# A change to a kernel

A Trainium2 kernel in raw Bass. Each change is traced through the code before it is run; then its result is given, and at the end why.

## The inputs

From the reference program:

~~~python
D_MODEL = 1024
BATCH = 1
SEQ = 512
DEPTH = 1
MEM_LEN = 256
RET_HEADS = 4
RET_HEAD_DIM = 128
RET_WIDTH = RET_HEADS * RET_HEAD_DIM
DIFF_HEADS = 4
DIFF_HALF_DIM = 64
DIFF_V_DIM = 2 * DIFF_HALF_DIM
DIFF_WIDTH = DIFF_HEADS * DIFF_V_DIM
MIX_WIDTH = RET_WIDTH + DIFF_WIDTH
IN_COLS = 4 * RET_WIDTH + 3 * DIFF_WIDTH
MEM_HEADS = 4
MEM_HEAD_DIM = D_MODEL // MEM_HEADS
D_FF = 2816
CHUNK = 128
Q_BLOCK = 128
EPS = 1e-6
NEG_BIG = -1e30
NEG_INF = -1e30
BIG = 1e30
NSA_HEADS = 16
NSA_GROUPS = 4
NSA_HPG = NSA_HEADS // NSA_GROUPS
NSA_DH = 64
NSA_SCALE = NSA_DH ** -0.5
CMP_BLOCK = 32
CMP_STRIDE = 16
CMP_HIDDEN = 128
SEL_BLOCK = 64
SEL_TOPK = 16
N_LOCAL_FORCED = 2
WINDOW = 512
SEL_QBLOCK = 32
WIN_QBLOCK = 128
ML_HEADS = 4
ML_DH = 128
ML_CHUNK = 64
CONV_WIDTH = 4
MEM_DH = 128
MEM_SCALE = MEM_DH ** -0.5
D_FF_2 = -(-8 * D_MODEL // (3 * 256)) * 256
N_BRANCH = 3
NSA_Q = NSA_HEADS * NSA_DH
NSA_KV = NSA_GROUPS * NSA_DH
ML_W = ML_HEADS * ML_DH
def setup_inputs(seed=0):
    out = dict(first_inputs(seed))
    for name, value in second_inputs(seed + 1).items():
        if name != "x":
            out[name + "_2"] = value
    return out
def setup_inputs(seed=0):
    import zlib
    import numpy as np
    out = dict(_drawn_inputs(seed))
    spreads = {}
    factors = {'norm_ffn1': 3.304,
     'ret_norm': 5.545,
     'diff_q_norm': 4.184,
     'diff_k_norm': 4.155,
     'diff_norm': 3.497,
     'norm_mem_q': 8.0,
     'norm_mem_kv': 8.0,
     'mem_q_norm': 8.0,
     'mem_k_norm': 8.0,
     'norm_ffn2': 6.054,
     'cmp_pe_k_2': 64.0,
     'ml_conv_b_2': 28.545,
     'g_mem_2': 5.377,
     'cmp_w1_k_2': 5.018,
     'cmp_w2_k_2': 5.064,
     'cmp_pe_v_2': 8.0,
     'ml_head_g_2': 8.0}
    for name, (base, spread) in spreads.items():
        noise = np.random.default_rng([zlib.crc32(name.encode()), seed]).standard_normal(out[name].shape)
        drawn = base * np.exp(spread * noise) if base else spread * noise
        out[name] = __import__('jax').numpy.asarray(drawn.astype(out[name].dtype))
    for name, factor in factors.items():
        out[name] = (out[name] * factor).astype(out[name].dtype)
    return out
~~~

## The kernel

This version passes the check below. Parts that the changes do not touch are left out, as marked.

~~~python
from contextlib import ExitStack, contextmanager
import numpy as np
import concourse.bass as bass
from concourse import mybir
F32 = mybir.dt.float32
ACT = mybir.ActivationFunctionType
ALU = mybir.AluOpType
AX = mybir.AxisListType
P = 128
D = 1024
T = 512
M = 256
KD = D // P
TT = T // P
MT = M // P
FF = 2816
KF = FF // P
KH = KF // 2
EPS = 1e-6
NEG = -1e30
HEADS = 4
CMP_L, CMP_S, CMP_N = 32, 16, 31
GROUPS = 4
LAM_INIT = 0.2
SLOTS = 6
G_FFN1, G_MIX, G_MEMQ, G_MEMKV, G_FFN2, G_OUT, G_PRE2, G_MEM2, G_POST2, G_PREF2, G_POSTF2 = range(0, 88, 8)
C_RET, C_DQ, C_DK, C_DN = 88, 89, 90, 91
C_MQ, C_MK = 92, 94
C_LAM = 96
C_HEAD = 100
C_HEADN = 11
C_GATEB = C_HEAD + HEADS * C_HEADN
C_PE = C_GATEB + 8
NPAR = C_PE + CMP_L
K_ID, K_ONE, K_BLK = 0, 128, 256
K_BASE = 384
K_CAUS = 0
K_CAUST = 512
K_CUM = 1024
K_CADD = 1536
K_CMUL = K_CADD + TT * CMP_N
K_SEL = K_CMUL + TT * CMP_N
NTAB = K_SEL + HEADS * P
NORM = dict(stats=1, free3=1, rcp=1, rinv=1, hs=KD)
SQUARES = dict(squares=KD, sums=KD, cleared=1)
CLEAR = dict(cleared=1)
RESCALE = dict(stats=1, free3=1, rcp=1, rinv=1, xs=KD, squares=KD, sums=KD, cleared=1)
FFN_UP = dict(products=4, free0=2, free1=2)
FFN_DOWN = dict(products=4, xs=2, squares=2, sums=2)
FFN_DOWN_Z = dict(products=4, free0=1, free1=1, squares=2, sums=2)
OUT_X = dict(products=4, xs=4, squares=4, sums=4)
OUT_Z = dict(products=4, free0=2, free1=2, squares=4, sums=4)
ADD_Z = dict(stats=1, free3=1, rcp=1, rinv=1, dve=KD, xs=KD, squares=KD, sums=KD, cleared=1)
ADD_Z_LAST = dict(stats=1, free3=1, rcp=1, rinv=1, dve=KD, xs=KD)
MEM_NORM = dict(stats=1, free3=1, rcp=1, rinv=1, mems=1)
RET = dict(products=4, free0=2, free1=1, free2=1, strips=1, scores=4, free4=2, free5=2, outs=1, free7=1,
           stats=2, free3=2, sqs=1, rcp=1, rinv=1, dve=1, cats=1)
LAM = dict(stats=1, free3=1, dve=3)
DIFF = dict(products=3, free0=1, free1=1, free2=1, strips=1, stats=3, free3=3, sqs=3, rcp=3, rinv=3,
            scores=8, free4=4, free5=4, negmax=8, exps=8, dve=16, probs=4, turned=4, free6=4,
            outs=1, free7=1, cats=1)
MEM1 = dict(products=6, free0=2, free1=2, free2=1, stats=2, free3=2, sqs=2, rcp=2, rinv=2, qks=4,
            scores=4, free4=2, free5=2, negmax=4, exps=4, dve=4, probs=4, turned=4, free6=4,
            outs=2, free7=2)
NJ = 32
NSA_PRE = dict(stats=1, free3=1, turned=1, free6=1)
NSA = dict(products=5, free0=2, free1=2, free2=1, heads=1, twins=1, stats=2, free3=2,
           scores=8 + NJ, free4=4 + NJ // 2, free5=4 + NJ // 2, cmps=4, negmax=NJ, exps=4 + NJ,
           dve=20 + NJ, probs=4 + NJ, turned=2 + 4 + NJ, free6=2 + 4 + NJ, outs=2, free7=2)
GATES = dict(gates=1, acts=5, free2=1, dve=4, stats=2, free3=2, turned=1, free6=1)
SPREAD = dict(scores=8, free4=4, free5=4)
ML = dict(products=4, free0=2, free1=1, free2=1, heads=1, dve=15, convs=2, exps=4, scores=4, free4=2,
          free5=2, outs=1, turned=1, free6=1, free7=1, sqs=1, stats=1, free3=1, rcp=1, rinv=1, cats=1)
MEM2 = dict(products=3, free0=1, free1=1, free2=1, scores=4, free4=2, free5=2, negmax=4, exps=4,
            dve=4, probs=4, turned=4, free6=4, outs=1, free7=1)
MERGE = dict(products=6, free0=3, free1=3, dve=2)
STREAM = [
# ... lines 78 to 86 left out
    def __init__(self):
        self.base = {**{f"free{b}": 1 for b in range(8)}, "cats": 1, "xs": 1}
        self.turn, self.events = None, {}
    def at(self, name, more=0):
        value = self.base.get(name, 0) + more
        if self.turn is not None and self.events.get(name, 0):
            value = self.turn * self.events[name] + value
        return value
    def past(self, events, turns=1):
        for name, k in events.items():
            self.base[name] = self.base.get(name, 0) + k * turns
        for slot in range(SLOTS):
            if slot in range(events.get("products", 0)):
                self.base[f"loads{slot}"] = self.base.get(f"loads{slot}", 0) + turns
    @contextmanager
    def turns(self, engine, turns, events):
        with engine.Fori(0, turns) as i:
            self.turn = i
            self.events = {**events, **{f"loads{s}": 1 for s in range(events["products"])}}
            yield i
        self.turn, self.events = None, {}
        self.past(events, turns)
def build(nc, xT, memT, mem2T, par, con, tab, headtab, w8, w11, w4, gatew, cmpw1, cmpw2, outT):
    with ExitStack() as ctx:
        def sb(name, *shape):
            return ctx.enter_context(nc.sbuf_tensor(name, [P, *shape], F32))
        def sem(name):
            return ctx.enter_context(nc.semaphore(name))
        bank = [ctx.enter_context(nc.psum_tensor(f"bank{b}", [P, 512], F32)) for b in range(8)]
# ... lines 116 to 121 left out
        params = sb("params", NPAR)
# ... lines 123 to 127 left out
        sq = sb("sq", 2, T)
        sqh = sb("sqh", 2, T)
        var = sb("var", T)
        rc = sb("rc", T)
        rinv = sb("rinv", T)
        silu = sb("silu", 3, T)
        qs = sb("qs", 2, T)
        ks = sb("ks", 2, T)
        vs = sb("vs", T)
        PT = sb("PT", TT, T)
        sc = sb("sc", 2, T)
        ex = sb("ex", 3, T)
        strip = sb("strip", T)
        lanes = sb("lanes", 64)
# ... lines 142 to 153 left out
        o_sb = sb("o_sb", 2, T)
# ... lines 155 to 164 left out
        le = lanes[:, 16:18]
        lprod = lanes[:, 18:20]
        maxs = lanes[:, 20:22]
        cmx, csum, cgate = lanes[:, 24:28], lanes[:, 28:32], lanes[:, 32:36]
        x_loaded = sem("x_loaded")
        params_loaded = sem("params_loaded")
        consts_loaded = sem("consts_loaded")
# ... lines 172 to 175 left out
        strips = sem("head_strip_loaded")
        twins = sem("key_twins_copied")
        stored = sem("stored")
        free = [sem(f"bank{b}_free") for b in range(8)]
        products = sem("panel_products")
        stats = sem("sums_over_partitions")
        scores = sem("scores_made")
        turned = sem("probs_turned")
        outs = sem("attention_out")
        gates_made = sem("gates_made")
        rcp = sem("reciprocal_mean_square")
        hs = sem("h_tiles")
        xs = sem("x_tiles")
        negmaxs = sem("negated_maxima")
        probs = sem("probabilities")
        cmps = sem("shifted_compressed_scores")
        cats = sem("head_outputs")
        mems = sem("memory_normed")
        qks = sem("queries_keys_normed")
        dves = sem("vector_steps")
        rinvs = sem("inverse_rms")
        squares = sem("squares")
        sqs = sem("head_squares")
# ... lines 199 to 201 left out
        sums = sem("square_sums")
        cleared = sem("sum_cleared")
        heads = sem("head_tables")
        zeros_set = sem("zeros_set")
        block = ctx.enter_context(nc.Block())
        @block.sync
        def _(sp):
            n = Counts()
            panel = {8: 0, KH: 0, 4: 0}
            source = {8: w8, KH: w11, 4: w4}
            before = 4
            for phase, (turns, events, ktiles) in enumerate(STREAM):
                c = len(ktiles)
                per = {k: ktiles.count(k) for k in set(ktiles)}
                first = 0
                if phase == 0:
                    for j in range(c):
                        sp.dma_start(slot[j][:, 0:8, :], w8[j]).then_inc(loaded[j], 16)
                    n.past(events)
                    panel[8] += c
                    first = 1
                with n.turns(sp, turns - first, events) as i:
                    for j, k in enumerate(ktiles):
                        sp.wait_ge(products, n.at("products", j + 1 - min(c, before)))
                        at = panel[k] + ktiles[:j].count(k) + i * per[k]
                        src = source[k][bass.ds(at, 1)].rearrange("a p k c -> p (a k) c")
                        sp.dma_start(slot[j][:, 0:k, :], src).then_inc(loaded[j], 16)
                for k in per:
                    panel[k] += per[k] * (turns - first)
                before = c
            n.past(ADD_Z_LAST)
            done = TOTAL["xs"] - KD
            for k in range(KD):
                sp.wait_ge(xs, done + k + 1)
                sp.dma_start(outT[k], x[:, k, :]).then_inc(stored, 16)
            sp.wait_ge(stored, 16 * KD)
        @block.gpsimd
        def _(pool):
            n = Counts()
            for z in (pc[:, :, :], hidv[:, :, :], vb[:, :, :], xp[:, :, 0:3]):
                last = pool.memset(z, 0.0)
            last.then_inc(zeros_set, 1)
            def clear_sum(stat):
                pool.wait_ge(stats, n.at("stats", stat))
                pool.memset(ssum[:, :], 0.0).then_inc(cleared, 1)
            def add_square(k, parity, width=T):
                pool.wait_ge(squares, n.at("squares", k + 1))
                pool.wait_ge(sums, n.at("sums", k))
                pool.tensor_tensor(ssum[:, 0:width], ssum[:, 0:width], sq[:, parity, 0:width],
                                   ALU.add).then_inc(sums, 1)
            def sum_tiles(stat, width=T):
                clear_sum(stat)
                pool.wait_ge(cleared, n.at("cleared", 1))
                for k in range(KD):
                    add_square(k, k % 2, width)
            def sum_in_turns(turns, events, per):
                with n.turns(pool, turns, events):
                    for k in range(per):
                        add_square(k, k % 2)
            def cleared_before_turns():
                clear_sum(0)
                n.past(CLEAR)
                pool.wait_ge(cleared, n.at("cleared"))
            def ffn(down, per):
                n.past(FFN_UP, KF // 2)
                cleared_before_turns()
                sum_in_turns(4, down, per)
# ... lines 269 to 314 left out
        def _(pe):
            n = Counts()
            def panel(j, out, moving, stationary_tokens=False, k0=0, ks_=KD, start=True, stop=True, ready=None):
                pe.wait_ge(loaded[j], 16 * n.at(f"loads{j}", 1))
                if stationary_tokens:
                    for t in range(moving.shape[2] // P):
                        for k in range(ks_):
                            mm = pe.matmul(out(t), moving[:, k, t * P:(t + 1) * P], slot[j][:, k, :],
                                           start=(k == 0), stop=(k == ks_ - 1))
                else:
                    for k in range(ks_):
                        if ready is not None:
                            pe.wait_ge(hs, ready - KD + k + 1)
                        mm = pe.matmul(out, slot[j][:, k, :], moving[:, k0 + k, :],
                                       start=(start and k == 0), stop=(stop and k == ks_ - 1))
                mm.then_inc(products, 1)
            def emptied(b, more=0):
                pe.wait_ge(free[b], n.at(f"free{b}", more))
            def stat(k, matrix, *sources):
                emptied(3, k)
                width = sources[0].shape[1]
                for a, s in enumerate(sources):
                    mm = pe.matmul(bank[3][:, 0:width], matrix, s, start=(a == 0),
                                   stop=(a == len(sources) - 1))
                mm.then_inc(stats, 1)
            def norm(width=T):
                pe.wait_ge(sums, n.at("sums"))
                stat(0, ones, ssum[:, 0:width])
# ... lines 343 to 359 left out
            def out_product(events, moving, ready_sem, ready):
                with n.turns(pe, 2, events):
                    for j in range(4):
                        if "xs" in events:
                            pe.wait_ge(xs, n.at("xs", j - 1))
                        else:
                            emptied(j % 2, j // 2)
                        pe.wait_ge(ready_sem, ready)
                        panel(j, bank[j % 2][:, :], moving)
            def scores_of(k, lhs, rhs, width):
                b = 4 + k % 2
                emptied(b, k // 2)
                for a in range(len(lhs)):
                    mm = pe.matmul(bank[b][:, 0:width], lhs[a], rhs[a], start=(a == 0), stop=(a == len(lhs) - 1))
                mm.then_inc(scores, 1)
            def turn_probs(k, tile, source, p):
                pe.wait_ge(probs, n.at("probs", p))
                emptied(6, k)
                for b in range(tile):
                    mm = pe.transpose(bank[6][:, b * P:(b + 1) * P], source[:, b * P:(b + 1) * P], ident)
                mm.then_inc(turned, 1)
            def causal_out(out, values, start=True):
                for j in range(TT):
                    mm = pe.matmul(out[:, j * P:T], values(j), PT[:, j, j * P:T], start=(start and j == 0),
                                   stop=(start and j == TT - 1), skip_group_check=not start)
                return mm
# ... lines 386 to 455 left out
            with n.turns(pe, HEADS, MEM1):
# ... lines 457 to 467 left out
                emptied(2)
                for c in range(2):
                    panel(4 + c, lambda t: bank[2][:, t * M + c * P:t * M + (c + 1) * P], memh, True)
                pe.wait_ge(qks, n.at("qks", 4))
                emptied(2, 1)
                for s in range(TT + 2):
                    if s < TT:
# ... lines 475 to 671 left out
        def _(act):
# ... lines 673 to 680 left out
            act.dma_start(w2[:, :], cmpw2).then_inc(cmp_loaded, 16)
            def square(k, parity, source, first=False):
                if not (first and k < 2):
                    act.wait_ge(sums, n.at("sums", k - 1))
                act.activation(sq[:, parity, 0:source.shape[1]], source, ACT.Square).then_inc(squares, 1)
            def root(k):
                act.wait_ge(rcp, n.at("rcp", k + 1))
                act.activation(rinv[:, :], rc[:, :], ACT.Sqrt).then_inc(rinvs, 1)
            def head_square(k, half, source, read):
                act.wait_ge(stats, n.at("stats", read))
                act.activation(sqh[:, half, 0:source.shape[1]], source, ACT.Square).then_inc(sqs, 1)
            def copy(out, source, b, scale=1.0):
                act.activation(out, source, ACT.Copy, scale=scale).then_inc(free[b], 1)
            def x_squares(turns, events, per):
                with n.turns(act, turns, events) as i:
                    for k in range(per):
                        act.wait_ge(xs, n.at("xs", k + 1))
                        square(k, k % 2, x[:, bass.ds(i * per + k, 1), :].rearrange("p a t -> p (a t)"))
            def z_squares(turns, events, per, z, panels_each):
                with n.turns(act, turns, events) as i:
                    for k in range(per):
                        b = k % 2
                        act.wait_ge(products, n.at("products", panels_each * (k + 1)))
                        square(k, k % 2, bank[b][:, :])
                        copy(z[:, bass.ds(i * per + k, 1), :].rearrange("p a t -> p (a t)"), bank[b][:, :], b)
            def norm():
                root(0)
                n.past(NORM)
            def ffn_up():
                with n.turns(act, KF // 2, FFN_UP):
                    for u in range(2):
                        act.wait_ge(products, n.at("products", 2 * u + 1))
                        act.wait_ge(free[1], n.at("free1", u - 1) if u else n.at("free1"))
                        act.activation(silu[:, u, :], bank[0][:, :], ACT.Silu).then_inc(free[0], 1)
            def ffn():
                ffn_up()
                n.past(CLEAR)
                x_squares(4, FFN_DOWN, 2)
                norm()
            def exponential(k, width):
                act.wait_ge(negmaxs, n.at("negmax", k + 1))
                act.activation(ex[:, k % 3, 0:width], sc[:, k % 2, 0:width], ACT.Exp, bias=negmax[:, k % 2:k % 2 + 1],
                               accum_out=esum[:, k % 3:k % 3 + 1]).then_inc(exps, 1)
            def place_turned(k, i, blocks):
                act.wait_ge(turned, n.at("turned", k + 1))
                copy(PT[:, 0:blocks, i * P:(i + 1) * P],
                     bank[6][:, 0:blocks * P].rearrange("p (a b) -> p a b", a=blocks), 6)
            act.wait_ge(x_loaded, 16)
            for k in range(KD):
                square(k, k % 2, x[:, k, :], first=True)
            n.past(SQUARES)
            norm()
# ... lines 733 to 737 left out
            def load_strip(i):
                act.wait_ge(cats, n.at("cats"))
                act.dma_start(strip[:, :], headtab[bass.ds(i, 1)].rearrange("a p t -> p (a t)")).then_inc(strips, 16)
            with n.turns(act, HEADS, RET) as i:
# ... lines 742 to 748 left out
                act.activation(silu[:, 0, :], bank[0][:, :], ACT.Silu).then_inc(free[0], 1)
                act.wait_ge(outs, n.at("outs", 1))
                copy(o_sb[:, 0, :], bank[7][:, :], 7)
                act.wait_ge(free[3], n.at("free3", 1))
                head_square(0, 0, o_sb[:, 1, :], 1)
                root(0)
            act.wait_ge(stats, n.at("stats", 1))
            act.activation(le, bank[3][:, 0:2], ACT.Exp).then_inc(free[3], 1)
            n.past(LAM)
            root(0)
            n.past(MEM_NORM)
            with n.turns(act, HEADS, DIFF) as i:
                load_strip(i + HEADS)
                for c in range(2):
                    act.wait_ge(products, n.at("products", c + 1))
                    head_square(c, c, bank[c][:, :], 0)
                root(0)
                root(1)
                act.wait_ge(products, n.at("products", 3))
                copy(vs[:, :], bank[2][:, :], 2)
                for s in range(8 + 4):
                    if s < 8:
                        exponential(s, (s // 2 + 1) * P)
                    if s >= 4 and s % 2 == 1:
                        i = (s - 4) // 2
                        place_turned(i, i, i + 1)
                act.wait_ge(outs, n.at("outs", 1))
                head_square(2, 0, bank[7][:, :], 2)
                root(2)
            n.past(CLEAR)
            x_squares(2, OUT_X, 4)
            norm()
            with n.turns(act, HEADS, MEM1) as i:
                for c in range(2):
                    act.wait_ge(products, n.at("products", c + 1))
                    act.wait_ge(stats, n.at("stats"))
                    mm = act.activation(sqh[:, c, :], bank[c][:, :], ACT.Square)
                mm.then_inc(sqs, 1)
                root(0)
                for c in range(2):
                    act.wait_ge(products, n.at("products", c + 3))
                    act.wait_ge(stats, n.at("stats", 1))
                    mm = act.activation(sqh[:, c, 0:M], bank[c][:, 0:M], ACT.Square)
                mm.then_inc(sqs, 1)
                root(1)
                act.wait_ge(products, n.at("products", 6))
                copy(vs[:, :], bank[2][:, :], 2)
                for s in range(TT + 2):
# ... lines 797 to 807 left out
            ffn_up()
            n.past(CLEAR)
            x_squares(4, FFN_DOWN, 2)
            root(0)
            for k in range(KD):
                act.wait_ge(xs, n.at("xs", k + 1))
                square(k, k % 2, x[:, k, :])
            n.past(RESCALE)
# ... lines 816 to 839 left out
            with n.turns(act, GROUPS, NSA) as i:
# ... lines 841 to 870 left out
                for s in range(NJ + 2):
# ... lines 872 to 879 left out
                    if s >= 3 and (s - 3) % 16 == 15:
                        pair = (s - 3) // 16
                        act.wait_ge(outs, n.at("outs", pair + 1))
                        copy(hid[:, bass.ds(i * 2 + pair, 1), :].rearrange("p a t -> p (a t)"), bank[7][:, :], 7)
                act.wait_ge(outs, n.at("outs", 2))
                copy(hid[:, bass.ds(i * 2 + 1, 1), :].rearrange("p a t -> p (a t)"), bank[7][:, :], 7)
            root(0)
            n.past(MEM_NORM)
            for s in range(8):
                act.wait_ge(scores, n.at("scores", s + 1))
# ... lines 890 to 892 left out
            with n.turns(act, HEADS, ML):
# ... lines 894 to 905 left out
                for j in range(TT):
                    act.wait_ge(dves, n.at("dve", 9 + j))
                    act.activation(hid[:, 18 + j, 0:T - j * P], hid[:, 18 + j, 0:T - j * P], ACT.Exp).then_inc(exps, 1)
                act.wait_ge(turned, n.at("turned", 1))
                act.activation(var[:, :], bank[6][:, :], ACT.Abs).then_inc(free[6], 1)
                act.wait_ge(free[7], n.at("free7", 1))
                head_square(0, 0, o_sb[:, 0, :], 0)
                root(0)
            with n.turns(act, HEADS, MEM2) as i:
                act.wait_ge(products, n.at("products", 1))
                copy(qs[:, 0, :], bank[0][:, :], 0, P ** -0.5)
# ... lines 917 to 927 left out
            with n.turns(act, KD, MERGE):
                for j in range(3):
                    act.wait_ge(products, n.at("products", 2 * j + 1))
                    act.wait_ge(free[1], n.at("free1", j) if j < 1 else n.at("free1", j - 1))
                    act.activation(silu[:, j, :], bank[0][:, :], ACT.Sigmoid).then_inc(free[0], 1)
            n.past(CLEAR)
            z_squares(2, OUT_Z, 4, hid, 1)
            root(0)
            for k in range(KD):
                act.wait_ge(xs, n.at("xs", k + 1))
                square(k, k % 2, x[:, k, :])
            n.past(ADD_Z)
            norm()
            ffn_up()
            n.past(CLEAR)
            z_squares(4, FFN_DOWN_Z, 2, big8, 2)
            root(0)
            n.past(ADD_Z_LAST)
        @block.vector
        def _(dve):
            n = Counts()
            def reciprocal_mean(k, r, scale, eps, width=T):
                dve.wait_ge(stats, n.at("stats", k + 1))
                dve.tensor_scalar(var[:, 0:width], bank[3][:, 0:width], scale, eps, ALU.mult, ALU.add).then_inc(free[3], 1)
                dve.wait_ge(free[3], n.at("free3", k + 1))
                dve.reciprocal(rc[:, 0:width], var[:, 0:width]).then_inc(rcp, 1)
                dve.wait_ge(rinvs, n.at("rinv", r + 1))
            def scaled(out, source, gain, width=T):
                return dve.scalar_tensor_tensor(out, source, gain, rinv[:, 0:width], ALU.mult, ALU.mult)
            def apply_norm(g):
                for k in range(KD):
                    scaled(h[:, k, :], x[:, k, :], params[:, g + k:g + k + 1]).then_inc(hs, 1)
            def norm(g):
                reciprocal_mean(0, 0, 1.0 / D, EPS)
                apply_norm(g)
                n.past(NORM)
            def tile(a, k):
                return a[:, bass.ds(k, 1), :].rearrange("p a t -> p (a t)")
            def ffn_up():
                with n.turns(dve, KF // 2, FFN_UP) as i:
                    for u in range(2):
                        dve.wait_ge(free[0], n.at("free0", u + 1))
                        dve.wait_ge(products, n.at("products", 2 * u + 2))
                        dve.tensor_tensor(tile(hid, i * 2 + u), silu[:, u, :], bank[1][:, :],
                                          ALU.mult).then_inc(free[1], 1)
            def ffn_down():
                n.past(CLEAR)
                with n.turns(dve, 4, FFN_DOWN) as i:
                    for u in range(2):
                        dve.wait_ge(products, n.at("products", 2 * u + 2))
                        dve.scalar_tensor_tensor(tile(x, i * 2 + u), bank[u][:, :], 0.5, tile(x, i * 2 + u),
                                                 ALU.mult, ALU.add).then_inc(xs, 1)
            def out_x():
                n.past(CLEAR)
                with n.turns(dve, 2, OUT_X) as i:
                    for k in range(4):
                        dve.wait_ge(products, n.at("products", k + 1))
                        dve.tensor_tensor(tile(x, i * 4 + k), bank[k % 2][:, :], tile(x, i * 4 + k),
                                          ALU.add).then_inc(xs, 1)
            def masked_scores(k, width, mask, b_more=0, s_more=0):
                b = 4 + k % 2
                dve.wait_ge(scores, n.at("scores", s_more + k + 1))
                dve.memset(lanes[:, 42:43], 0.0)
                dve.tensor_tensor_reduce(sc[:, k % 2, 0:width], bank[b][:, 0:width], mask, 1.0, -3e38,
                                         ALU.add, ALU.max, maxs[:, k % 2:k % 2 + 1]).then_inc(free[b], 1)
                dve.wait_ge(free[b], n.at(f"free{b}", b_more + k // 2 + 1))
                dve.tensor_scalar(negmax[:, k % 2:k % 2 + 1], maxs[:, k % 2:k % 2 + 1], -1.0, None,
                                  ALU.mult).then_inc(negmaxs, 1)
            def normalise(k, width, gate=None, d_more=0, e_more=0):
                dve.wait_ge(exps, n.at("exps", e_more + k + 1))
                dve.reciprocal(rsm[:, k % 3:k % 3 + 1], esum[:, k % 3:k % 3 + 1]).then_inc(dves, 1)
                dve.wait_ge(dves, n.at("dve", d_more + k + 1))
                e = ex[:, k % 3, 0:width]
                if gate is None:
                    dve.tensor_scalar(e, e, rsm[:, k % 3:k % 3 + 1], None, ALU.mult).then_inc(probs, 1)
                else:
                    dve.tensor_scalar(e, e, rsm[:, k % 3:k % 3 + 1], gate, ALU.mult, ALU.mult).then_inc(probs, 1)
# ... lines 1005 to 1015 left out
            with n.turns(dve, HEADS, RET) as i:
# ... lines 1017 to 1024 left out
                dve.wait_ge(stats, n.at("stats", 1))
                dve.wait_ge(free[7], n.at("free7", 1))
                dve.scalar_tensor_tensor(o_sb[:, 1, :], bank[3][:, :], -1.0 / P, o_sb[:, 0, :],
                                         ALU.mult, ALU.add).then_inc(free[3], 1)
                reciprocal_mean(1, 0, 1.0 / P, EPS)
                scaled(o_sb[:, 1, :], o_sb[:, 1, :], params[:, C_RET:C_RET + 1]).then_inc(dves, 1)
                dve.wait_ge(dves, n.at("dve", 1))
                dve.wait_ge(free[0], n.at("free0", 2))
                dve.tensor_tensor(tile(hid, i), o_sb[:, 1, :], silu[:, 0, :], ALU.mult).then_inc(cats, 1)
            dve.tensor_tensor(lprod[0:64, :], params[0:64, C_LAM:C_LAM + 2], params[0:64, C_LAM + 2:C_LAM + 4],
                              ALU.mult).then_inc(dves, 1)
            dve.tensor_scalar(dn_gain, params[:, C_DN:C_DN + 1], 1.0 - LAM_INIT, None, ALU.mult).then_inc(dves, 1)
            dve.wait_ge(free[3], n.at("free3", 1))
            dve.tensor_scalar(nlam, le[:, 1:2], le[:, 0:1], -LAM_INIT, ALU.subtract, ALU.add).then_inc(dves, 1)
            n.past(LAM)
            dve.wait_ge(dves, n.at("dve"))
            def norm_memory(g):
                reciprocal_mean(0, 0, 1.0 / D, EPS, M)
                for k in range(KD):
                    last = scaled(memh[:, k, :], memh[:, k, :], params[:, g + k:g + k + 1], M)
                last.then_inc(mems, 1)
                n.past(MEM_NORM)
            norm_memory(G_MEMKV)
            with n.turns(dve, HEADS, DIFF) as i:
                reciprocal_mean(0, 0, 1.0, 64 * EPS)
                scaled(qs[:, 0, :], bank[0][:, :], params[:, C_DQ:C_DQ + 1]).then_inc(free[0], 1)
                reciprocal_mean(1, 1, 1.0 / 64, EPS)
                scaled(ks[:, 0, :], bank[1][:, :], params[:, C_DK:C_DK + 1]).then_inc(free[1], 1)
                dve.wait_ge(strips, 16 * n.at("strips", 1))
                for s in range(8 + 1):
                    if s < 8:
                        width = (s // 2 + 1) * P
                        masked_scores(s, width, strip[:, T - width:T])
                    if s >= 1:
# ... lines 1059 to 1066 left out
                        else:
                            dve.tensor_scalar(r, r, nlam, None, ALU.mult).then_inc(dves, 1)
                            dve.wait_ge(dves, n.at("dve", 2 * a + 2))
                            dve.scalar_tensor_tensor(o_sb[:, row % 2, 0:width], e, r, ex[:, (a - 1) % 3, 0:width],
                                                     ALU.mult, ALU.add).then_inc(probs, 1)
                reciprocal_mean(2, 2, 1.0 / P, EPS)
                scaled(tile(hid, i + HEADS), bank[7][:, :], dn_gain).then_inc(free[7], 1)
                dve.wait_ge(free[7], n.at("free7", 1))
                dve.tensor_copy(lanes[:, 40:41], lanes[:, 8:9]).then_inc(cats, 1)
            out_x()
            norm(G_MEMQ)
            with n.turns(dve, HEADS, MEM1):
                reciprocal_mean(0, 0, 1.0, M * EPS)
                for c in range(2):
                    dve.wait_ge(sqs, n.at("sqs", 1))
                    scaled(qs[:, c, :], bank[c][:, :], params[:, C_MQ + c:C_MQ + c + 1]).then_inc(free[c], 1)
                dve.tensor_copy(lanes[:, 41:42], lanes[:, 8:9]).then_inc(qks, 2)
                reciprocal_mean(1, 1, 1.0 / M, EPS, M)
                for c in range(2):
                    scaled(ks[:, c, 0:M], bank[c][:, 0:M], params[:, C_MK + c:C_MK + c + 1], M).then_inc(free[c], 1)
                dve.tensor_copy(lanes[:, 41:42], lanes[:, 8:9]).then_inc(qks, 2)
                for s in range(TT + 1):
                    if s < TT:
                        masked_scores(s, M, no_mask)
# ... lines 1091 to 1093 left out
            norm(G_FFN2)
            ffn_up()
            ffn_down()
            reciprocal_mean(0, 0, 1.0 / D, EPS)
            for k in range(KD):
                scaled(x[:, k, :], x[:, k, :], params[:, G_OUT + k:G_OUT + k + 1]).then_inc(xs, 1)
            n.past(RESCALE)
            norm(G_PRE2)
# ... lines 1102 to 1173 left out
            with n.turns(dve, HEADS, ML) as i:
# ... lines 1175 to 1190 left out
                for j in range(TT):
# ... lines 1192 to 1194 left out
                    dve.scalar_tensor_tensor(PT[:, j, j * P:T], bank[b][:, 0:w], P ** -0.5, hid[:, 18 + j, 0:w],
                                             ALU.mult, ALU.mult).then_inc(free[b], 1)
                dve.wait_ge(free[6], n.at("free6", 1))
                dve.tensor_tensor(var[:, :], var[:, :], tile(emb, i), ALU.max).then_inc(dves, 1)
                dve.wait_ge(dves, n.at("dve", 13))
                dve.reciprocal(rc[:, :], var[:, :]).then_inc(dves, 1)
                dve.wait_ge(dves, n.at("dve", 14))
                dve.wait_ge(outs, n.at("outs", 1))
                dve.tensor_tensor(o_sb[:, 0, :], bank[7][:, :], rc[:, :], ALU.mult).then_inc(free[7], 1)
                reciprocal_mean(0, 0, 1.0 / P, EPS)
                scaled(o_sb[:, 1, :], o_sb[:, 0, :], hp[:, 10:11]).then_inc(dves, 1)
                dve.wait_ge(dves, n.at("dve", 15))
                dve.wait_ge(free[0], n.at("free0", 2))
                dve.tensor_tensor(tile(hid, i + 8), o_sb[:, 1, :], silu[:, 0, :], ALU.mult).then_inc(cats, 1)
            with n.turns(dve, HEADS, MEM2):
# ... lines 1210 to 1214 left out
            with n.turns(dve, KD, MERGE) as i:
# ... lines 1216 to 1223 left out
                dve.wait_ge(dves, n.at("dve", 1))
                dve.tensor_tensor(tile(big8, i), sc[:, 0, :], ex[:, 2, :], ALU.add).then_inc(dves, 1)
            def add_z(z, g, events):
                reciprocal_mean(0, 0, 1.0 / D, EPS)
                for k in range(KD + 1):
                    if k < KD:
                        scaled(z[:, k, :], z[:, k, :], params[:, g + k:g + k + 1]).then_inc(dves, 1)
                    if k >= 1:
                        dve.wait_ge(dves, n.at("dve", k))
                        dve.tensor_tensor(x[:, k - 1, :], x[:, k - 1, :], z[:, k - 1, :], ALU.add).then_inc(xs, 1)
                n.past(events)
# ... lines 1235 to 1242 left out
TOTAL = {"xs": 1 + 2 * 8 + 2 * 8 + 8 + 8 + 8}
def _panels(np_, w, cols, k0=0, k1=None):
    w = w[k0:k1]
    a = w.reshape(w.shape[0] // P, P, w.shape[1])
    return [np_.ascontiguousarray(a[:, :, c].transpose(1, 0, 2)) for c in cols]
# ... lines 1248 to 1272 left out
def kernel(**inputs):
# ... lines 1274 to 1277 left out
    I = {k: _np.asarray(v) for k, v in inputs.items()}
    def W(name):
        return I[name][0]
    def cols(start, width=P):
        return slice(start, start + width)
    def two(a, b, width=64):
        return _np.r_[a:a + width, b:b + width]
    w8, w11, w4 = [], [], []
    def ffn(w1, w3, w2, off3=0):
        for f in range(KF):
            w8.extend(_panels(_np, w1, [cols(f * P)]))
            w8.extend(_panels(_np, w3, [cols(off3 + f * P)]))
        for m in range(KD):
            for half in range(2):
                w11.extend(_panels(_np, w2, [cols(m * P)], half * KH * P, (half + 1) * KH * P))
# ... lines 1293 to 1307 left out
        def kv(b):
            return kv0 + b * 256 + g * 64
# ... lines 1310 to 1359 left out
    args = [nc.dram_tensor(k, a.shape, _mybir.dt.from_np(a.dtype), kind="ExternalInput").ap() for k, a in arrays.items()]
    args.append(nc.dram_tensor("outT", (KD, P, T), _mybir.dt.float32, kind="ExternalOutput").ap())
# ... lines 1362 to 1365 left out
~~~

## The check

Each version is built for the chip and then run in the instruction-level simulator with its race detector on. The run must end, and the outputs must be finite and agree with the reference within bounds. A version can fail by a data race, a semaphore race, a deadlock, NaN or inf, wrong values, a read of memory that it has not written, or a refusal by the build. The simulator fills memory that was never written with NaN and refuses most reads of bytes that still belong to an earlier tile. The race detector takes semaphore waits and drains, with what follows from them, as order. Queue order serves between TensorE's matmuls and transposes, except in the row-tile case below; on another engine it does not order a compute instruction's write after an earlier compute instruction's read, whatever the distance. It also counts as data races, when nothing orders them, two engines on one PSUM bank and 32-partition quadrant, reads included; two matmuls from different row tiles of one tiling mode into one bank and quadrant; and two Pool instructions in which different Q7 cores both read or both write the same 16 partitions, the cores being counted from each operand's start partition. A wait on an engine's compute instruction covers its earlier compute instructions. Most reads of SBUF or PSUM bytes last written under another tensor's name are refused, padding included.

## Change 1, to the kernel above

~~~diff
--- before.py
+++ after.py
@@ -41,25 +41,25 @@
 K_CMUL = K_CADD + TT * CMP_N
 K_SEL = K_CMUL + TT * CMP_N
 NTAB = K_SEL + HEADS * P
-NORM = dict(stats=1, free3=1, rcp=1, rinv=1, hs=KD)
+NORM = dict(stats=1, free3=1, rinv=1, hs=KD)
 SQUARES = dict(squares=KD, sums=KD, cleared=1)
 CLEAR = dict(cleared=1)
-RESCALE = dict(stats=1, free3=1, rcp=1, rinv=1, xs=KD, squares=KD, sums=KD, cleared=1)
+RESCALE = dict(stats=1, free3=1, rinv=1, xs=KD, squares=KD, sums=KD, cleared=1)
 FFN_UP = dict(products=4, free0=2, free1=2)
 FFN_DOWN = dict(products=4, xs=2, squares=2, sums=2)
 FFN_DOWN_Z = dict(products=4, free0=1, free1=1, squares=2, sums=2)
 OUT_X = dict(products=4, xs=4, squares=4, sums=4)
 OUT_Z = dict(products=4, free0=2, free1=2, squares=4, sums=4)
-ADD_Z = dict(stats=1, free3=1, rcp=1, rinv=1, dve=KD, xs=KD, squares=KD, sums=KD, cleared=1)
-ADD_Z_LAST = dict(stats=1, free3=1, rcp=1, rinv=1, dve=KD, xs=KD)
-MEM_NORM = dict(stats=1, free3=1, rcp=1, rinv=1, mems=1)
+ADD_Z = dict(stats=1, free3=1, rinv=1, dve=KD, xs=KD, squares=KD, sums=KD, cleared=1)
+ADD_Z_LAST = dict(stats=1, free3=1, rinv=1, dve=KD, xs=KD)
+MEM_NORM = dict(stats=1, free3=1, rinv=1, mems=1)
 RET = dict(products=4, free0=2, free1=1, free2=1, strips=1, scores=4, free4=2, free5=2, outs=1, free7=1,
-           stats=2, free3=2, sqs=1, rcp=1, rinv=1, dve=1, cats=1)
+           stats=2, free3=2, sqs=1, rinv=1, dve=1, cats=1)
 LAM = dict(stats=1, free3=1, dve=3)
-DIFF = dict(products=3, free0=1, free1=1, free2=1, strips=1, stats=3, free3=3, sqs=3, rcp=3, rinv=3,
+DIFF = dict(products=3, free0=1, free1=1, free2=1, strips=1, stats=3, free3=3, sqs=3, rinv=3,
             scores=8, free4=4, free5=4, negmax=8, exps=8, dve=16, probs=4, turned=4, free6=4,
             outs=1, free7=1, cats=1)
-MEM1 = dict(products=6, free0=2, free1=2, free2=1, stats=2, free3=2, sqs=2, rcp=2, rinv=2, qks=4,
+MEM1 = dict(products=6, free0=2, free1=2, free2=1, stats=2, free3=2, sqs=2, rinv=2, qks=4,
             scores=4, free4=2, free5=2, negmax=4, exps=4, dve=4, probs=4, turned=4, free6=4,
             outs=2, free7=2)
 NJ = 32
@@ -70,7 +70,7 @@
 GATES = dict(gates=1, acts=5, free2=1, dve=4, stats=2, free3=2, turned=1, free6=1)
 SPREAD = dict(scores=8, free4=4, free5=4)
 ML = dict(products=4, free0=2, free1=1, free2=1, heads=1, dve=15, convs=2, exps=4, scores=4, free4=2,
-          free5=2, outs=1, turned=1, free6=1, free7=1, sqs=1, stats=1, free3=1, rcp=1, rinv=1, cats=1)
+          free5=2, outs=1, turned=1, free6=1, free7=1, sqs=1, stats=1, free3=1, rinv=1, cats=1)
 MEM2 = dict(products=3, free0=1, free1=1, free2=1, scores=4, free4=2, free5=2, negmax=4, exps=4,
             dve=4, probs=4, turned=4, free6=4, outs=1, free7=1)
 MERGE = dict(products=6, free0=3, free1=3, dve=2)
@@ -128,8 +128,7 @@
         sq = sb("sq", 2, T)
         sqh = sb("sqh", 2, T)
         var = sb("var", T)
-        rc = sb("rc", T)
-        rinv = sb("rinv", T)
+        rinv = sb("rinv", 2, T)
         silu = sb("silu", 3, T)
         qs = sb("qs", 2, T)
         ks = sb("ks", 2, T)
@@ -165,6 +164,7 @@
         le = lanes[:, 16:18]
         lprod = lanes[:, 18:20]
         maxs = lanes[:, 20:22]
+        eps_1, eps_64, eps_m = lanes[:, 48:49], lanes[:, 49:50], lanes[:, 50:51]
         cmx, csum, cgate = lanes[:, 24:28], lanes[:, 28:32], lanes[:, 32:36]
         x_loaded = sem("x_loaded")
         params_loaded = sem("params_loaded")
@@ -183,7 +183,6 @@
         turned = sem("probs_turned")
         outs = sem("attention_out")
         gates_made = sem("gates_made")
-        rcp = sem("reciprocal_mean_square")
         hs = sem("h_tiles")
         xs = sem("x_tiles")
         negmaxs = sem("negated_maxima")
@@ -240,6 +239,8 @@
             n = Counts()
             for z in (pc[:, :, :], hidv[:, :, :], vb[:, :, :], xp[:, :, 0:3]):
                 last = pool.memset(z, 0.0)
+            for e, value in ((eps_1, EPS), (eps_64, 64 * EPS), (eps_m, M * EPS)):
+                last = pool.memset(e, value)
             last.then_inc(zeros_set, 1)
             def clear_sum(stat):
                 pool.wait_ge(stats, n.at("stats", stat))
@@ -683,9 +684,11 @@
                 if not (first and k < 2):
                     act.wait_ge(sums, n.at("sums", k - 1))
                 act.activation(sq[:, parity, 0:source.shape[1]], source, ACT.Square).then_inc(squares, 1)
-            def root(k):
-                act.wait_ge(rcp, n.at("rcp", k + 1))
-                act.activation(rinv[:, :], rc[:, :], ACT.Sqrt).then_inc(rinvs, 1)
+            def root(k, stat, scale, eps, width=T):
+                act.wait_ge(stats, n.at("stats", stat + 1))
+                act.activation(var[:, 0:width], bank[3][:, 0:width], ACT.Ln, scale=scale, bias=eps).then_inc(free[3], 1)
+                act.wait_ge(free[3], n.at("free3", stat + 1))
+                act.activation(rinv[:, k % 2, 0:width], var[:, 0:width], ACT.Exp, scale=-0.5).then_inc(rinvs, 1)
             def head_square(k, half, source, read):
                 act.wait_ge(stats, n.at("stats", read))
                 act.activation(sqh[:, half, 0:source.shape[1]], source, ACT.Square).then_inc(sqs, 1)
@@ -704,7 +707,7 @@
                         square(k, k % 2, bank[b][:, :])
                         copy(z[:, bass.ds(i * per + k, 1), :].rearrange("p a t -> p (a t)"), bank[b][:, :], b)
             def norm():
-                root(0)
+                root(0, 0, 1.0 / D, eps_1)
                 n.past(NORM)
             def ffn_up():
                 with n.turns(act, KF // 2, FFN_UP):
@@ -726,6 +729,7 @@
                 copy(PT[:, 0:blocks, i * P:(i + 1) * P],
                      bank[6][:, 0:blocks * P].rearrange("p (a b) -> p a b", a=blocks), 6)
             act.wait_ge(x_loaded, 16)
+            act.wait_ge(zeros_set, 1)
             for k in range(KD):
                 square(k, k % 2, x[:, k, :], first=True)
             n.past(SQUARES)
@@ -751,19 +755,19 @@
                 copy(o_sb[:, 0, :], bank[7][:, :], 7)
                 act.wait_ge(free[3], n.at("free3", 1))
                 head_square(0, 0, o_sb[:, 1, :], 1)
-                root(0)
+                root(0, 1, 1.0 / P, eps_1)
             act.wait_ge(stats, n.at("stats", 1))
             act.activation(le, bank[3][:, 0:2], ACT.Exp).then_inc(free[3], 1)
             n.past(LAM)
-            root(0)
+            root(0, 0, 1.0 / D, eps_1, M)
             n.past(MEM_NORM)
             with n.turns(act, HEADS, DIFF) as i:
                 load_strip(i + HEADS)
                 for c in range(2):
                     act.wait_ge(products, n.at("products", c + 1))
                     head_square(c, c, bank[c][:, :], 0)
-                root(0)
-                root(1)
+                root(0, 0, 1.0, eps_64)
+                root(1, 1, 1.0 / 64, eps_1)
                 act.wait_ge(products, n.at("products", 3))
                 copy(vs[:, :], bank[2][:, :], 2)
                 for s in range(8 + 4):
@@ -774,7 +778,7 @@
                         place_turned(i, i, i + 1)
                 act.wait_ge(outs, n.at("outs", 1))
                 head_square(2, 0, bank[7][:, :], 2)
-                root(2)
+                root(2, 2, 1.0 / P, eps_1)
             n.past(CLEAR)
             x_squares(2, OUT_X, 4)
             norm()
@@ -784,13 +788,13 @@
                     act.wait_ge(stats, n.at("stats"))
                     mm = act.activation(sqh[:, c, :], bank[c][:, :], ACT.Square)
                 mm.then_inc(sqs, 1)
-                root(0)
+                root(0, 0, 1.0, eps_m)
                 for c in range(2):
                     act.wait_ge(products, n.at("products", c + 3))
                     act.wait_ge(stats, n.at("stats", 1))
                     mm = act.activation(sqh[:, c, 0:M], bank[c][:, 0:M], ACT.Square)
                 mm.then_inc(sqs, 1)
-                root(1)
+                root(1, 1, 1.0 / M, eps_1, M)
                 act.wait_ge(products, n.at("products", 6))
                 copy(vs[:, :], bank[2][:, :], 2)
                 for s in range(TT + 2):
@@ -808,7 +812,7 @@
             ffn_up()
             n.past(CLEAR)
             x_squares(4, FFN_DOWN, 2)
-            root(0)
+            root(0, 0, 1.0 / D, eps_1)
             for k in range(KD):
                 act.wait_ge(xs, n.at("xs", k + 1))
                 square(k, k % 2, x[:, k, :])
@@ -883,7 +887,7 @@
                         copy(hid[:, bass.ds(i * 2 + pair, 1), :].rearrange("p a t -> p (a t)"), bank[7][:, :], 7)
                 act.wait_ge(outs, n.at("outs", 2))
                 copy(hid[:, bass.ds(i * 2 + 1, 1), :].rearrange("p a t -> p (a t)"), bank[7][:, :], 7)
-            root(0)
+            root(0, 0, 1.0 / D, eps_1, M)
             n.past(MEM_NORM)
             for s in range(8):
                 act.wait_ge(scores, n.at("scores", s + 1))
@@ -910,7 +914,7 @@
                 act.activation(var[:, :], bank[6][:, :], ACT.Abs).then_inc(free[6], 1)
                 act.wait_ge(free[7], n.at("free7", 1))
                 head_square(0, 0, o_sb[:, 0, :], 0)
-                root(0)
+                root(0, 0, 1.0 / P, eps_1)
             with n.turns(act, HEADS, MEM2) as i:
                 act.wait_ge(products, n.at("products", 1))
                 copy(qs[:, 0, :], bank[0][:, :], 0, P ** -0.5)
@@ -932,7 +936,7 @@
                     act.activation(silu[:, j, :], bank[0][:, :], ACT.Sigmoid).then_inc(free[0], 1)
             n.past(CLEAR)
             z_squares(2, OUT_Z, 4, hid, 1)
-            root(0)
+            root(0, 0, 1.0 / D, eps_1)
             for k in range(KD):
                 act.wait_ge(xs, n.at("xs", k + 1))
                 square(k, k % 2, x[:, k, :])
@@ -941,24 +945,20 @@
             ffn_up()
             n.past(CLEAR)
             z_squares(4, FFN_DOWN_Z, 2, big8, 2)
-            root(0)
+            root(0, 0, 1.0 / D, eps_1)
             n.past(ADD_Z_LAST)
         @block.vector
         def _(dve):
             n = Counts()
-            def reciprocal_mean(k, r, scale, eps, width=T):
-                dve.wait_ge(stats, n.at("stats", k + 1))
-                dve.tensor_scalar(var[:, 0:width], bank[3][:, 0:width], scale, eps, ALU.mult, ALU.add).then_inc(free[3], 1)
-                dve.wait_ge(free[3], n.at("free3", k + 1))
-                dve.reciprocal(rc[:, 0:width], var[:, 0:width]).then_inc(rcp, 1)
+            def inverse_rms(r=0):
                 dve.wait_ge(rinvs, n.at("rinv", r + 1))
-            def scaled(out, source, gain, width=T):
-                return dve.scalar_tensor_tensor(out, source, gain, rinv[:, 0:width], ALU.mult, ALU.mult)
+            def scaled(out, source, gain, width=T, r=0):
+                return dve.scalar_tensor_tensor(out, source, gain, rinv[:, r % 2, 0:width], ALU.mult, ALU.mult)
             def apply_norm(g):
                 for k in range(KD):
                     scaled(h[:, k, :], x[:, k, :], params[:, g + k:g + k + 1]).then_inc(hs, 1)
             def norm(g):
-                reciprocal_mean(0, 0, 1.0 / D, EPS)
+                inverse_rms()
                 apply_norm(g)
                 n.past(NORM)
             def tile(a, k):
@@ -1026,7 +1026,7 @@
                 dve.wait_ge(free[7], n.at("free7", 1))
                 dve.scalar_tensor_tensor(o_sb[:, 1, :], bank[3][:, :], -1.0 / P, o_sb[:, 0, :],
                                          ALU.mult, ALU.add).then_inc(free[3], 1)
-                reciprocal_mean(1, 0, 1.0 / P, EPS)
+                inverse_rms()
                 scaled(o_sb[:, 1, :], o_sb[:, 1, :], params[:, C_RET:C_RET + 1]).then_inc(dves, 1)
                 dve.wait_ge(dves, n.at("dve", 1))
                 dve.wait_ge(free[0], n.at("free0", 2))
@@ -1039,17 +1039,17 @@
             n.past(LAM)
             dve.wait_ge(dves, n.at("dve"))
             def norm_memory(g):
-                reciprocal_mean(0, 0, 1.0 / D, EPS, M)
+                inverse_rms()
                 for k in range(KD):
                     last = scaled(memh[:, k, :], memh[:, k, :], params[:, g + k:g + k + 1], M)
                 last.then_inc(mems, 1)
                 n.past(MEM_NORM)
             norm_memory(G_MEMKV)
             with n.turns(dve, HEADS, DIFF) as i:
-                reciprocal_mean(0, 0, 1.0, 64 * EPS)
+                inverse_rms()
                 scaled(qs[:, 0, :], bank[0][:, :], params[:, C_DQ:C_DQ + 1]).then_inc(free[0], 1)
-                reciprocal_mean(1, 1, 1.0 / 64, EPS)
-                scaled(ks[:, 0, :], bank[1][:, :], params[:, C_DK:C_DK + 1]).then_inc(free[1], 1)
+                inverse_rms(1)
+                scaled(ks[:, 0, :], bank[1][:, :], params[:, C_DK:C_DK + 1], r=1).then_inc(free[1], 1)
                 dve.wait_ge(strips, 16 * n.at("strips", 1))
                 for s in range(8 + 1):
                     if s < 8:
@@ -1069,21 +1069,21 @@
                             dve.wait_ge(dves, n.at("dve", 2 * a + 2))
                             dve.scalar_tensor_tensor(o_sb[:, row % 2, 0:width], e, r, ex[:, (a - 1) % 3, 0:width],
                                                      ALU.mult, ALU.add).then_inc(probs, 1)
-                reciprocal_mean(2, 2, 1.0 / P, EPS)
+                inverse_rms(2)
                 scaled(tile(hid, i + HEADS), bank[7][:, :], dn_gain).then_inc(free[7], 1)
                 dve.wait_ge(free[7], n.at("free7", 1))
                 dve.tensor_copy(lanes[:, 40:41], lanes[:, 8:9]).then_inc(cats, 1)
             out_x()
             norm(G_MEMQ)
             with n.turns(dve, HEADS, MEM1):
-                reciprocal_mean(0, 0, 1.0, M * EPS)
+                inverse_rms()
                 for c in range(2):
                     dve.wait_ge(sqs, n.at("sqs", 1))
                     scaled(qs[:, c, :], bank[c][:, :], params[:, C_MQ + c:C_MQ + c + 1]).then_inc(free[c], 1)
                 dve.tensor_copy(lanes[:, 41:42], lanes[:, 8:9]).then_inc(qks, 2)
-                reciprocal_mean(1, 1, 1.0 / M, EPS, M)
+                inverse_rms(1)
                 for c in range(2):
-                    scaled(ks[:, c, 0:M], bank[c][:, 0:M], params[:, C_MK + c:C_MK + c + 1], M).then_inc(free[c], 1)
+                    scaled(ks[:, c, 0:M], bank[c][:, 0:M], params[:, C_MK + c:C_MK + c + 1], M, r=1).then_inc(free[c], 1)
                 dve.tensor_copy(lanes[:, 41:42], lanes[:, 8:9]).then_inc(qks, 2)
                 for s in range(TT + 1):
                     if s < TT:
@@ -1094,7 +1094,7 @@
             norm(G_FFN2)
             ffn_up()
             ffn_down()
-            reciprocal_mean(0, 0, 1.0 / D, EPS)
+            inverse_rms()
             for k in range(KD):
                 scaled(x[:, k, :], x[:, k, :], params[:, G_OUT + k:G_OUT + k + 1]).then_inc(xs, 1)
             n.past(RESCALE)
@@ -1197,11 +1197,11 @@
                 dve.wait_ge(free[6], n.at("free6", 1))
                 dve.tensor_tensor(var[:, :], var[:, :], tile(emb, i), ALU.max).then_inc(dves, 1)
                 dve.wait_ge(dves, n.at("dve", 13))
-                dve.reciprocal(rc[:, :], var[:, :]).then_inc(dves, 1)
+                dve.reciprocal(ex[:, 0, :], var[:, :]).then_inc(dves, 1)
                 dve.wait_ge(dves, n.at("dve", 14))
                 dve.wait_ge(outs, n.at("outs", 1))
-                dve.tensor_tensor(o_sb[:, 0, :], bank[7][:, :], rc[:, :], ALU.mult).then_inc(free[7], 1)
-                reciprocal_mean(0, 0, 1.0 / P, EPS)
+                dve.tensor_tensor(o_sb[:, 0, :], bank[7][:, :], ex[:, 0, :], ALU.mult).then_inc(free[7], 1)
+                inverse_rms()
                 scaled(o_sb[:, 1, :], o_sb[:, 0, :], hp[:, 10:11]).then_inc(dves, 1)
                 dve.wait_ge(dves, n.at("dve", 15))
                 dve.wait_ge(free[0], n.at("free0", 2))
@@ -1224,7 +1224,7 @@
                 dve.wait_ge(dves, n.at("dve", 1))
                 dve.tensor_tensor(tile(big8, i), sc[:, 0, :], ex[:, 2, :], ALU.add).then_inc(dves, 1)
             def add_z(z, g, events):
-                reciprocal_mean(0, 0, 1.0 / D, EPS)
+                inverse_rms()
                 for k in range(KD + 1):
                     if k < KD:
                         scaled(z[:, k, :], z[:, k, :], params[:, g + k:g + k + 1]).then_inc(dves, 1)
~~~

### Trace

1. The diff, in order.
- The event dictionaries lose `rcp`; `stats`, `free3` and `rinv` keep their counts.
- `rc` goes, and `rinv` becomes [P, 2, T].
- `eps_1`, `eps_64`, `eps_m` are new names for `lanes[:, 48:51]`.
- Semaphore `rcp` goes.
- Pool writes the three eps columns before `last.then_inc(zeros_set, 1)`.
- `root` now does two ScalarE steps: Ln from bank 3 into `var` (increments `free[3]`), then Exp from `var` into `rinv[:, k % 2]` (increments `rinvs`).
- All callers of `root` get a stat index, scale and eps, and some a width.
- ScalarE gains `act.wait_ge(zeros_set, 1)` at its start.
- VectorE's `reciprocal_mean` becomes `inverse_rms`, a bare wait on `rinvs`; `scaled` gains `r`.
- ML uses `ex[:, 0, :]` in place of `rc`.

2. Is the arithmetic right? exp(-0.5 · ln(scale·s + eps)) is the inverse root of the mean. The stage constants match: 1/D and EPS, 1.0 and 64·EPS, 1/64 and EPS, 1.0 and M·EPS, 1/M and EPS, 1/P and EPS. The argument is at least EPS where the sum of squares is zero, so Ln stays finite. The Trainium skill's page "ScalarE: Activation LUTs" gives ACTIVATE as func(scale·in + bias) with a per-partition pointer bias allowed, so a [P, 1] column is a legal bias.

3. Who writes the eps columns before the first Ln? Pool's memsets, and the increment sits on the last one. A wait on it covers the earlier ones, and `act.wait_ge(zeros_set, 1)` comes before the first square. Closed. Some other lane slices are on lines left out; those printed here (8, 16 to 35, 40 to 42) miss 48 to 50.

4. Do the `free3` counts still agree? In RET, VectorE's centring makes increment 1 and Ln makes increment 2. `root(0, 1, ...)` waits stats 2, then free3 2. PE's `emptied(3, 1)` needs increment 1 before it makes stat 1, so the two increments are ordered. In DIFF the increments are Ln 0, 1, 2, each behind its own stat. NORM has one and one. No cycle: Ln needs PE, Exp needs Ln, VectorE needs Exp.

5. Which order went with `reciprocal_mean`? Formerly VectorE issued `reciprocal(rc).then_inc(rcp)` after its previous `scaled` instructions, and ScalarE waited `rcp` before it wrote `rinv`. That wait covered VectorE's earlier reads of `rinv`. VectorE also waited `rinvs` before it touched `var` again. Both edges are gone, so each pair of successive roots needs some other path.

6. NORM to RET, first turn. VectorE waits rinv, writes h with eight `hs`, and PE's h products wait `hs`. ScalarE then waits `products`, which follow `hs` 8. The read of `var` by Exp and the reads of `rinv` by `scaled` are ordered. RET turn 1 to 2: `load_strip` waits `cats`, which VectorE raises after its `scaled`. Closed by that wait; the last turn goes through LAM, whose `lprod` product VectorE issues after RET's work. The PE wait for it is on a line left out.

7. MEM_NORM to DIFF, turn 0. ScalarE runs `root(0, 0, 1.0 / D, eps_1, M)`: Ln to `var[:, 0:256]`, Exp to `rinv[:, 0, 0:256]`. VectorE then does eight `scaled(memh...)`, all reading `rinv[:, 0, 0:256]`, and raises `mems` only on the last. ScalarE's next waits are:
- `load_strip`: `n.at("cats")` at turn 0, met by RET's last `cats`, before MEM_NORM.
- `products` 1 and 2 of DIFF: panels into banks 0 and 1. Those banks were last freed in RET, by the Silu copy and VectorE's RET work.
- `head_square`: `n.at("stats", 0)`, MEM_NORM's own stat.
- `root(0, 0, 1.0, eps_64)`: stats +1, where PE waits `sqs` and `free3`, the latter raised by MEM_NORM's Ln.

None of these follows `mems` or a VectorE instruction after `inverse_rms()`. ScalarE's Exp then writes `rinv[:, 0, 0:512]`, overlapping the bytes that `memh` scaling may still be reading. Only a PE wait on `mems` in the left-out lines could order it; DIFF's own operands do not need `memh`, which the printed code first consumes in MEM1's value panels.

8. The same place, for `var`: MEM_NORM's Exp reads `var`, and DIFF's Ln writes it on the same engine. Queue order does not order a write after an earlier read there. `free[3]` was raised by the Ln in front of the Exp, so it does not cover the Exp.

9. Inside DIFF: `root(0, 0, 1.0, eps_64)` then `root(1, 1, 1.0 / 64, eps_1)`. Exp 0 reads `var[:, 0:512]`; Ln 1 writes all 512 columns after only `stats` +2. By `emptied(3, 1)`, stat 1 needs free3 +1, raised by Ln 0, and the square in `sqh[:, 1]`, issued before Ln 0. Nothing on that printed path waits for `rinvs` +1. The two slots of `rinv` keep Exp 1 off VectorE's slot 0, yet `var` has a single slot. `wait_ge(free[3], stat + 1)` inside root 1 comes after Ln 1, too late. The PE body of DIFF is left out; a wait there on `free[0]` before stat 1 would be a closing edge, and the stat needs no such wait for its data.

10. Root 1 to root 2 in DIFF: `outs` +1 needs probabilities, hence scores, hence `ks` scaled with rinv +2. Ordered. The next turn's root 0 has `load_strip` waiting on `cats`, raised after `scaled(tile(hid...))`. Ordered.

11. MEM1: root 0 to root 1 passes `products` c+3 into banks 0 and 1, which VectorE frees by `scaled(qs...)` after rinv +1. That closes `var` here, unlike DIFF. RESCALE, ADD_Z: each following square waits `xs` k+1, which VectorE raises after its `scaled`, so the next norm is behind all reads.

12. ML: `reciprocal(ex[:, 0, :], var)` writes `ex`, which an earlier stage read. The MEM2 `exponential` writes of `ex` come after `cats`-side VectorE work through scores and negmax. ScalarE's Ln writes `var` after `free7` +1, which VectorE raises after its reciprocal read. Closed by `act.wait_ge(free[7], n.at("free7", 1))`. ML's new `ex` bytes against earlier users lie in lines left out.

13. Weighing: numbers, counts and eps are sound. The removed `rcp` handshake leaves `rinv` slot 0 open from `norm_memory` to DIFF's first Exp, and `var` open between Exp 0 and Ln 1 in DIFF's turns. A happens-before detector would flag either on any schedule, unless unseen PE waits intervene in both. The `var` overlap at MEM_NORM to DIFF would be met about first. Forecast: a data race.

Verdict before the run: it fails with a data race (chance of passing: 7 in 100).

### Result

The version failed with a data race.

~~~text
RaceCondition: Single-core race (core 0)
WRITE(rinv) without proper synchronization with prior op READ(rinv) which is DVE instruction #89, but this WRITE is only synchronized with DVE instructions through #79.
Prior Instruction I-5135 : DVE TensorScalarPtr out=[dt.float32@memh_set+1792:[[2048, 128], [1, 256]]] in=[dt.float32@memh_set+1792:[[2048, 128], [1, 256]], dt.float32@params_set+31:[[184, 128], [1, 1]], dt.float32@rinv_set:[[1024, 128], [1, 256]]] op0=AluOpType.mult reverse0=False op1=AluOpType.mult reverse1=False apply_transpose=False is_tensor_scalar_addr=False is_scalar_tensor_tensor=True is_tensor_tensor_scan=False negate_second_output=False  update:S[memory_normed]++1
Current Instruction I-3782 : ACT Activation wait:S[bank3_free]>=R[Activation_tmp_3779] out=[dt.float32@rinv_set:[[1024, 128], [1, 512]]] in=[dt.float32@var_set:[[512, 128], [1, 512]], 0, -0.5, 0] func=ActivationFunctionType.Exp  update:S[inverse_rms]++1
~~~

## Trying a fix

Step 7 found it: `WRITE(rinv)` I-3782 is the Exp of DIFF's first `root(0, 0, 1.0, eps_64)`; DVE #89 is `norm_memory`'s last `scaled`, raising `memory_normed`, while ScalarE is ordered only through #79. A wait on `mems` supplies this; step 9's `var` slip needs one on `rinvs`.

~~~diff
--- before.py
+++ after.py
@@ -686,4 +686,5 @@
                 act.activation(sq[:, parity, 0:source.shape[1]], source, ACT.Square).then_inc(squares, 1)
             def root(k, stat, scale, eps, width=T):
+                act.wait_ge(rinvs, n.at("rinv", k))
                 act.wait_ge(stats, n.at("stats", stat + 1))
                 act.activation(var[:, 0:width], bank[3][:, 0:width], ACT.Ln, scale=scale, bias=eps).then_inc(free[3], 1)
@@ -762,4 +763,5 @@
             root(0, 0, 1.0 / D, eps_1, M)
             n.past(MEM_NORM)
+            act.wait_ge(mems, n.at("mems"))
             with n.turns(act, HEADS, DIFF) as i:
                 load_strip(i + HEADS)
~~~

The `mems` increment sits on the last of eight `memh` products and covers the others, so DIFF's first Exp follows every read. Waiting `rinvs` for k earlier roots puts each Ln behind the previous Exp's read of `var`. Both waits count only earlier work, so neither should deadlock. The remaining risk is a race hidden behind the first one, likely around ML's new use of `ex` or left-out users of `lanes`. A pass is more likely than not. Chance of passing: 77 in 100.

The patched version failed with a data race.

~~~text
RaceCondition: Single-core race (core 0)
WRITE(lanes) without proper synchronization with prior op WRITE(lanes) which is DVE instruction #332, but this WRITE is only synchronized with DVE instructions through #331.
Prior Instruction I-5437 : DVE TensorCopy out=[dt.float32@lanes_set+41:[[64, 128], [1, 1]]] in=[dt.float32@lanes_set+8:[[64, 128], [1, 1]]]  update:S[queries_keys_normed]+=2
Current Instruction I-5443 : DVE TensorCopy out=[dt.float32@lanes_set+41:[[64, 128], [1, 1]]] in=[dt.float32@lanes_set+8:[[64, 128], [1, 1]]]  update:S[queries_keys_normed]+=2
~~~

### A second try, on top of the first

The first fault is gone; another that it hid now shows. I-5437 and I-5443 are MEM1's two `tensor_copy` writes to `lanes[:, 41:42]`, each raising `qks` by 2. The first is DVE #332, and the second is ordered only through #331, likely the last `scaled(qs...)` raising `free[1]`. The old `reciprocal_mean(1, ...)` raised `rcp` behind the first copy; ScalarE waited for it before `rinvs`, which closed the loop back to VectorE. Change 1's `inverse_rms(1)` waits only for work that needs the banks freed before that copy. A repair can supply completion of copy one, and its own `qks` count does so. Across turns, PE's wait for `qks` 4 before the scores orders the copies. The other printed places keep paths, those of the `o_sb` writes of RET and ML through `free[3]`, `free[7]`, `cats` or `dves`.

~~~diff
--- before.py
+++ after.py
@@ -1085,4 +1085,5 @@
                 dve.tensor_copy(lanes[:, 41:42], lanes[:, 8:9]).then_inc(qks, 2)
                 inverse_rms(1)
+                dve.wait_ge(qks, n.at("qks", 2))
                 for c in range(2):
                     scaled(ks[:, c, 0:M], bank[c][:, 0:M], params[:, C_MK + c:C_MK + c + 1], M, r=1).then_inc(free[c], 1)
~~~

VectorE alone raises `qks`, by 2 at the first copy, and MEM1 counts 4 per turn, so `n.at("qks", 2)` is exactly that copy and has no way to deadlock. The second increment follows the wait, so the count is free of a race too. No semaphore total changes. What remains is a later hidden race where the lost handshake served, likely in ML with `ex`, or a numerical surprise from Ln and Exp; a pass stays more likely. Chance of passing: 77 in 100.

The patched version passed the check.

The pass confirms a cure for the two reported races, in this check; the patched version was not run on a chip. `rinvs` inside `root` was tested by no run alone, so step 9's fault stays unproven, and for k = 0 its wait likely adds spare order. The hidden race that the first try foresaw was on `lanes`, but in printed lines of MEM1; the one in ML that both tries thought likely did not appear. The `mems` wait gives up overlap of `memh` scaling with DIFF's `load_strip` and squares.

## Why change 1 failed

By the check, a write needs a wait that covers the other engine's earlier read. The removed `act.wait_ge(rcp, ...)` supplied it, because VectorE issued each `reciprocal` after its earlier `scaled` reads.

The second fault has its own rule: in this check, queue order did not order two VectorE writes of the same bytes, though the instructions are alike and only two others stand between them. The round trip through `rcp` and `rinvs` had protected them. Both copies take `lanes[:, 8:9]` and write a column that no printed line reads, so as far as the printed code shows, their order changes no result, and the added `qks` wait serves the check alone.

A chip can be harmed by the first fault: the Trainium skill's architecture page says engines run in parallel and synchronize only through semaphores, so memory could be scaled with DIFF's query roots.

The trace in hindsight. Step 7 decided it, with the exact pair. Step 8 is false in leaving `var` open from MEM_NORM to DIFF. `head_square` is issued after MEM_NORM's Exp, its `sqs` increment covers that Exp, and DIFF's stat needs those squares before Ln waits on `stats`. Step 13's "The `var` overlap at MEM_NORM to DIFF would be met about first" fails likewise. This closure takes from step 7 the unprinted PE wait on `sqs`.

Step 9's fault, Exp 0 against Ln 1 within DIFF, rested partly on the PE body left out, and no message showed it. The patched version guards it with `act.wait_ge(rinvs, n.at("rinv", k))` in every `root`.

Step 5 listed `rinv` and `var` as what the handshake protected. It also ordered VectorE behind its own earlier writes, and step 11, which walked MEM1 for the banks and `var`, passed over the two `tensor_copy` writes to `lanes[:, 41:42]`.

To carry over. When a producer-consumer handshake is removed because its computation moves to another engine, list the buffer reads that its wait also covered, and the engine's own earlier writes that its round trip covered, scratch columns included. Within each phase and at every change of phase, find another wait that orders the next overwrite behind the last of them.
